# A change to a kernel

A Trainium2 kernel in raw Bass. Each change is traced through the code before it is run; then its result is given, and at the end why.

## The inputs

From the reference program:

~~~python
D_MODEL = 1024
BATCH = 1
SEQ = 512
DEPTH = 2
DEC_BATCH = 8
DEC_SEQ = 8
PAST_LEN = 1024
PAGE_SIZE = 128
HEAD_DIM = 64
SWA_WIDTH = D_MODEL // 2
N_Q_HEADS = SWA_WIDTH // HEAD_DIM
N_KV_HEADS = 2
Q_PER_KV = N_Q_HEADS // N_KV_HEADS
KV_WIDTH = N_KV_HEADS * HEAD_DIM
WINDOW = 128
ROPE_THETA = 500000.0
ROT_DIM = HEAD_DIM // 4
POOL_WINDOWS = (2, 4, 8, 16)
N_POOL_GROUPS = 4
POOL_WIDTH = D_MODEL // 4
POOL_GROUP = POOL_WIDTH // N_POOL_GROUPS
POOL_STATE = max(POOL_WINDOWS) - 1
N_MEM = 256
N_X_HEADS = 4
X_WIDTH = N_X_HEADS * HEAD_DIM
N_BRANCH = 3
IN_COLS = POOL_WIDTH + SWA_WIDTH + 2 * KV_WIDTH + X_WIDTH + N_BRANCH * D_MODEL
SPLITS = (POOL_WIDTH,
          POOL_WIDTH + SWA_WIDTH,
          POOL_WIDTH + SWA_WIDTH + KV_WIDTH,
          POOL_WIDTH + SWA_WIDTH + 2 * KV_WIDTH,
          POOL_WIDTH + SWA_WIDTH + 2 * KV_WIDTH + X_WIDTH)
D_FF = 256 * math.ceil(8 * D_MODEL / 3 / 256)
ALPHA = (2 * DEPTH) ** 0.25
BETA = (8 * DEPTH) ** -0.25
~~~

The reference program's inputs, by name, type and shape:

~~~text
x_prompt: float32 [1, 512, 1024]
x_sample: float32 [8, 8, 1024]
cache_swa_k: float32 [2, 8, 128, 2, 64]
cache_swa_v: float32 [2, 8, 128, 2, 64]
state_pool: float32 [2, 8, 15, 256]
cache_mem_k: float32 [2, 8, 256, 4, 64]
cache_mem_v: float32 [2, 8, 256, 4, 64]
mem_prompt: float32 [1, 256, 1024]
w_mem_k: float32 [2, 1024, 256]
w_mem_v: float32 [2, 1024, 256]
ffn1_w_gate: float32 [2, 1024, 2816]
ffn1_w_up: float32 [2, 1024, 2816]
ffn1_w_down: float32 [2, 2816, 1024]
ln1_g: float32 [2, 1024]
ln1_b: float32 [2, 1024]
w_in: float32 [2, 1024, 4352]
pool_mix: float32 [2, 4, 64, 64]
pool_scale: float32 [2, 256]
attn_sink: float32 [2, 8]
w_br_pool: float32 [2, 256, 1024]
w_br_swa: float32 [2, 512, 1024]
w_br_cross: float32 [2, 256, 1024]
w_o: float32 [2, 1024, 1024]
ln2_g: float32 [2, 1024]
ln2_b: float32 [2, 1024]
ffn2_w_gate: float32 [2, 1024, 2816]
ffn2_w_up: float32 [2, 1024, 2816]
ffn2_w_down: float32 [2, 2816, 1024]
ln3_g: float32 [2, 1024]
ln3_b: float32 [2, 1024]
~~~

## The kernel

This version passes the check below. Parts that the changes do not touch are left out, as marked.

~~~python
from contextlib import ExitStack
import concourse.bass as bass
from concourse import mybir
F32 = mybir.dt.float32
F32R = mybir.dt.float32r
ALU = mybir.AluOpType
ACT = mybir.ActivationFunctionType
AX = mybir.AxisListType
L = 2
P = 128
D = 1024
KC = D // P
T_PROMPT = 512
DEC_B, DEC_T = 8, 8
T = T_PROMPT + DEC_B * DEC_T
TH = T // 2
# ... lines 17 to 23 left out
N_GATE_EARLY = 12
ALPHA = (2 * 2) ** 0.25
LN_EPS = 1e-5
# ... lines 27 to 32 stand in the diff
Q_IN = 34
Q_GATES = 39
Q_MERGE = 45
Q_WO = 55
PAIRS = 93
# ... lines 38 to 64 left out
C_COS, C_SIN, C_ID, C_ROT, C_ONES = 0, T, 2 * T, 2 * T + P, 2 * T + 2 * P
# ... lines 66 to 75 left out
TMP = XP_P + DEC_B * XP_S
def build(nc, wblk, x0, mem0, cst_d, par_d, mks_d, mvs_d, kcs_d, vcs_d, sps_d,
          y_out, kT_out, v_out, poolp_out, pools_out, mk_out, mv_out, kc_out, vc_out):
    with ExitStack() as ctx:
        def sb(name, shape, dt=F32):
            return ctx.enter_context(nc.sbuf_tensor(name, [P] + shape, dt))
        def sem(name):
            return ctx.enter_context(nc.semaphore(name))
# ... lines 84 to 89 left out
        tmp = sb("tmp", [4, TMP])
# ... lines 91 to 93 left out
        eps = sb("eps", [1])
        prob1 = sb("prob1", [4 * 256])
# ... lines 96 to 116 left out
        parts = {}
        for name, n in (("q", 4 * T), ("k", T), ("v", 5 * P), ("xq", 2 * T), ("xpp", 2 * XP_P), ("xps", 2 * DEC_B * XP_S),
                        ("prob0", 4 * 256), ("pt", 2 * 512), ("qbd", DEC_B * 64), ("xbd", 2 * DEC_B * 32)):
            parts[name] = at(name, off, [n])
            off += (n * 4 + 31) // 32 * 32
        assert off <= MB + 2 * KC * T * 4
        q = parts["q"][:, :].rearrange("p (g t) -> p g t", g=4)
        k = parts["k"]
        v = parts["v"][:, :].rearrange("p (s c) -> p s c", s=5)
        xq = parts["xq"][:, :].rearrange("p (c t) -> p c t", c=2)
        xpp = parts["xpp"][:, :].rearrange("p (c t) -> p c t", c=2)
        xps = parts["xps"][:, :].rearrange("p (c b t) -> p c b t", c=2, b=DEC_B)
        pt = parts["pt"]
        prob = [parts["prob0"], prob1]
        qbd = parts["qbd"][:, :].rearrange("p (b r) -> p b r", b=DEC_B)
        xbd = parts["xbd"][:, :].rearrange("p (c b r) -> p c b r", c=2, b=DEC_B)
        pair = [ctx.enter_context(nc.psum_tensor(f"pair{i}", [P, 2, 512], F32)) for i in range(2)]
        S = ctx.enter_context(nc.psum_tensor("S", [P, 2, 512], F32))
        TP = ctx.enter_context(nc.psum_tensor("TP", [P, 2, 512], F32))
        ident = cst[:, C_ID:C_ID + P]
        rot = cst[:, C_ROT:C_ROT + P]
        ones = cst[:, C_ONES:C_ONES + P]
        def halves(t):
            return t[:, :, 0:TH]
        def two(ap):
            return ap.rearrange("p (h t) -> p h t", h=2)
        cst_in, mem_in, x_in, par_in = sem("cst_in"), sem("mem_in"), sem("x_in"), sem("par_in")
        raw_in = [sem("raw_in0"), sem("raw_in1")]
        mem_out, memkv_in = sem("mem_out"), sem("memkv_in")
        caches_in, values_in, state_in = sem("caches_in"), sem("values_in"), sem("state_in")
        stored, final_out = sem("stored"), sem("final_out")
        w_hi, w_lo = sem("w_hi"), sem("w_lo")
        blk_done = sem("blk_done")
        pair_free = [sem("pair_free0"), sem("pair_free1")]
        s_free, t_free = sem("s_free"), sem("t_free")
        x_hi = sem("x_hi")
        x_lo, x_lo_p = sem("x_lo"), sem("x_lo_p")
        x_full = sem("x_full")
# ... lines 155 to 162 stand in the diff
        tr_done, pt_half, pv_done, y_hi = sem("tr_done"), sem("pt_half"), sem("pv_done"), sem("y_hi")
        diff_ready, mix_done = sem("diff_ready"), sem("mix_done")
        merge_sum, merge_hi, merge_ready = sem("merge_sum"), sem("merge_hi"), sem("merge_ready")
        small_set = sem("small_set")
        block = ctx.enter_context(nc.Block())
        def pq(l, off):
            return l * PAIRS + (PAIR_MEM + off)
        def n_use(l, off):
            return l * USES + (U_MEM + off)
        def s_count(l, name):
# ... lines 173 to 182 stand in the diff
                return x_lo_p, l * (6 * m) + (n * 2 * m + h * m + BY_POOL.index(c) + 1)
            m = len(BY_DVE)
            return x_lo, l * (6 * m) + (n * 2 * m + h * m + BY_DVE.index(c) + 1)
# ... lines 186 to 193 stand in the diff
            return MERGED.index(mm)
        def score_view(t, kind):
            if kind == "swa_sample":
                if t is S:
# ... lines 198 to 226 left out
        def _(sp):
# ... lines 228 to 249 left out
            with sp.Fori(0, L) as l:
# ... lines 251 to 255 left out
                sp.wait_ge(x_full, x_full_count(l, 0))
# ... lines 257 to 296 left out
            sp.wait_ge(x_full, x_full_count(L, 0))
# ... lines 298 to 301 left out
        def _(act):
            act.sem_inc(pair_free[0], 1)
            act.sem_inc(pair_free[1], 1)
            act.sem_inc(s_free, 1)
            act.sem_inc(t_free, 1)
            act.sem_inc(x_full, 1)
            def round_w(qq, s, first=False):
                act.wait_ge(raw_in[s], (qq + 1) * 16)
                if not first:
                    act.wait_ge(blk_done, qq * 2 + s - 1)
                nc.scalar.activation(wh[:, s, :], raw[:, s, :], ACT.Copy).then_inc(w_hi, 1)
# ... lines 313 to 318 left out
            for h in range(2):
                for c in range(KC):
                    nc.scalar.activation(xh[:, c, half(h)], x[:, c, half(h)], ACT.Copy).then_inc(x_hi, 1)
            with act.Fori(0, L) as l:
                for what in range(2):
                    for s in range(2):
                        b = l * 4 + (2 * what + s)
                        act.wait_ge(blk_done, b + 1)
                        dst = mtmp[:, bass.ds(l, 1), :].rearrange("p o n -> p (o n)")
                        src = pair[s][:, 0, 0:N_MEM]
# ... lines 329 to 331 left out
                            nc.scalar.activation(
                                dst[:, 2 * N_MEM:].rearrange("p (j f) -> p j f", j=2)[:, :, s * P:(s + 1) * P],
                                src.rearrange("p (j f) -> p j f", j=2), ACT.Copy).then_inc(pair_free[s], 1)
# ... lines 335 to 340 stand in the diff
                    qq = pq(l, Q_GU[f]) + j
                    u = n_use(l, U_GU[f]) + j
                    act.wait_ge(blk_done, qq * 2 + 1)
                    act.wait_ge(pair_free[1], u + 1)
                    nc.scalar.activation(two(tmp[:, 0, 0:T]), halves(pair[0]), ACT.Silu).then_inc(pair_free[0], 1)
                    round_w(qq + 1, 0)
# ... lines 347 to 370 stand in the diff
                        b = par[:, P_LN + 16 * n + 8 + c:P_LN + 16 * n + 8 + c + 1]
                        last = nc.scalar.activation(xh[:, c, half(h)], x[:, c, half(h)], ACT.Identity, bias=b)
                        if c in BY_POOL:
# ... lines 374 to 379 stand in the diff
                layer_norm(l, 0, pq(l, Q_IN))
                prime(ACT.Exp)
                def in_blk(off, s):
                    act.wait_ge(blk_done, pq(l, Q_IN + off) * 2 + s + 1)
# ... lines 384 to 392 left out
                nc.scalar.activation(v[0:64, 4, :], pair[1][0:64, 1, 0:P], ACT.Copy).then_inc(pair_free[1], 1)
                round_w(pq(l, Q_IN + 3), 1)
                for c in range(2):
                    in_blk(3, c)
                    nc.scalar.activation(two(xq[:, c, :]), halves(pair[c]), ACT.Copy, scale=HD ** -0.5).then_inc(pair_free[c], 1)
                    round_w(pq(l, Q_IN + 4), c)
                def softmax_exp(i):
# ... lines 400 to 405 left out
                    for j in range(2 * na):
                        last = nc.scalar.activation(dst[:, j // 2, j % 2, f:], src[:, j // 2, j % 2, f:], ACT.Exp,
                                                    bias=small[:, j:j + 1], accum_out=small[:, 8 + j:9 + j])
                    if kind in ("cross", "cross_sample"):
                        last.then_inc(s_free, 1)
                        act.drain().then_inc(exp_done, 1)
                    else:
                        nc.scalar.activation(small[:, 16:20], small[:, 4:8], ACT.Exp).then_inc(exp_done, 1)
                def copy_pt(i):
                    kind = GROUPS[i][0]
                    act.wait_ge(tr_done, l * NG + i + 1)
                    if kind == "swa_sample":
                        nc.scalar.activation(pt[:, 0:512], TP[:, 0, :], ACT.Copy)
                        nc.scalar.activation(pt[0:64, 512:1024], TP[0:64, 1, :], ACT.Copy).then_inc(t_free, 1)
                    elif kind == "cross_sample":
                        nc.scalar.activation(pt[:, 0:512], TP[:, 0, :], ACT.Copy).then_inc(t_free, 1)
                    elif first_key(GROUPS[i]):
                        nc.scalar.activation(pt[:, 512:1024], TP[:, 1, :], ACT.Copy).then_inc(t_free, 1)
                    else:
                        nc.scalar.activation(pt[:, :].rearrange("p (a n) -> p a n", a=2), TP[:, :, :], ACT.Copy).then_inc(t_free, 1)
# ... lines 426 to 430 left out
                def pool_hi(c):
                    act.wait_ge(mix_done, l * 2 + c + 1)
                    nc.scalar.activation(two(yh[:, c, :]), halves(S), ACT.Copy, scale=par[:, P_SCALE + c:P_SCALE + c + 1]).then_inc(y_hi, 1)
                softmax_exp(0)
                for i in range(NG):
# ... lines 436 to 448 left out
                    else:
                        gi = i - 2
                        act.wait_ge(blk_done, pq(l, Q_GATES) * 2 + gi + 1)
# ... lines 452 to 456 left out
                with act.Fori(0, 2) as i:
                    for n, (what, mm) in enumerate(MERGE_STEPS):
                        qq = pq(l, Q_MERGE + n // 2) + i * 5
                        act.wait_ge(blk_done, qq * 2 + n % 2 + 1)
                        if what < 3:
                            m_old = i * 2 + (mm - 4)
                            act.wait_ge(merge_sum, l * 8 + i * 4 + (mm - 4) + 1)
                            nc.scalar.activation(two(gates[:, bass.ds((m_old * 3 + what) * T, T)]), halves(pair[n % 2]),
                                                 ACT.Tanh, scale=0.5).then_inc(pair_free[n % 2], 1)
                            round_w(qq + 1, n % 2)
                        else:
                            round_w(qq + 1, n % 2)
                            act.wait_ge(merge_sum, l * 8 + i * 4 + merge_order(mm) + 1)
# ... lines 470 to 478 stand in the diff
        @block.vector
        def _(dve):
            def rest_w(qq, s):
                dve.wait_ge(w_hi, qq * 2 + s + 1)
                nc.vector.tensor_tensor(wl[:, s, :], raw[:, s, :], wh[:, s, :].bitcast(F32), ALU.subtract).then_inc(w_lo, 1)
            nc.vector.memset(eps[:, :], LN_EPS)
# ... lines 485 to 487 left out
            nc.vector.tensor_tensor(meml[:, :, :], mem[:, :, :], memh[:, :, :].bitcast(F32), ALU.subtract).then_inc(mem_ready, 1)
            for s in range(2):
                rest_w(0, s)
            for h in range(2):
                for c in BY_DVE:
                    dve.wait_ge(x_hi, x_hi_count(0, 0, h, c))
                    nc.vector.tensor_tensor(xl[:, c, half(h)], x[:, c, half(h)], xh[:, c, half(h)].bitcast(F32),
                                            ALU.subtract).then_inc(x_lo, 1)
# ... lines 496 to 508 stand in the diff
                    qq = pq(l, Q_GU[f]) + j
                    u = n_use(l, U_GU[f]) + j
                    rest_w(qq + 1, 0)
                    dve.drain()
                    dve.wait_ge(blk_done, qq * 2 + 2)
                    dve.wait_ge(pair_free[0], u + 2)
                    nc.vector.scalar_tensor_tensor(out=two(tmp[:, 1, 0:T]), in0=two(tmp[:, 0, 0:T]), scalar=0.5,
                                                   in1=halves(pair[1]), op0=ALU.mult, op1=ALU.mult).then_inc(pair_free[1], 1)
                    rest_w(qq + 1, 1)
# ... lines 518 to 582 stand in the diff
                nc.vector.memset(qbd, 0.0)
                nc.vector.memset(xbd, 0.0)
                def rope(i):
                    dst = q[:, i, :] if i < 4 else k[:, :]
                    dve.drain()
                    dve.wait_ge(rot_done, l * 5 + i + 1)
                    nc.vector.tensor_tensor(dst, tmp[:, i % 2, 0:T], cst[:, C_COS:C_COS + T], ALU.mult)
                    nc.vector.tensor_tensor(two(prob[0][:, 0:T]), two(cst[:, C_SIN:C_SIN + T]), halves(S), ALU.mult).then_inc(s_free, 1)
                    dve.drain()
                    nc.vector.tensor_tensor(dst, dst, prob[0][:, 0:T], ALU.add).then_inc(rope_done, 1)
# ... lines 593 to 613 left out
                def softmax_max(i):
# ... lines 615 to 618 left out
                    if kind == "swa":
# ... lines 620 to 622 left out
                        last.then_inc(s_free, 1)
                    elif kind == "swa_sample":
# ... lines 625 to 629 left out
                        last.then_inc(s_free, 1)
                    masked = kind in ("swa", "swa_sample")
                    if masked:
                        dve.drain()
# ... lines 634 to 637 left out
                    if masked:
                        dve.drain()
                        if kind == "swa":
                            kv = GROUPS[i][2]
                            nc.vector.tensor_tensor(small[:, 0:4], small[:, 0:4], small[:, 32 + 4 * kv:36 + 4 * kv], ALU.min)
                            dve.drain()
# ... lines 644 to 650 left out
                def softmax_div(i):
# ... lines 652 to 655 left out
                    if kind in ("swa", "swa_sample"):
                        nc.vector.tensor_tensor(small[:, 8:12], small[:, 8:12], small[:, 16:20], ALU.add)
                        dve.drain()
                    nc.vector.reciprocal(small[:, 20:20 + nj], small[:, 8:8 + nj])
                    dve.drain()
# ... lines 661 to 667 left out
                def out_lo(i):
# ... lines 669 to 671 left out
                    last.then_inc(t_free, 1)
                def pool_lo(c):
                    dve.wait_ge(y_hi, l * (NG + 2) + 4 + 2 * c + 1)
                    nc.vector.scalar_tensor_tensor(out=two(yl[:, c, :]), in0=halves(S), scalar=par[:, P_SCALE + c:P_SCALE + c + 1],
                                                   in1=two(yh[:, c, :]).bitcast(F32), op0=ALU.mult, op1=ALU.subtract).then_inc(s_free, 1)
# ... lines 677 to 687 left out
                with dve.Fori(0, 2) as i:
                    for n, (what, mm) in enumerate(MERGE_STEPS):
                        qq = pq(l, Q_MERGE + n // 2) + i * 5
                        rest_w(qq + 1, n % 2)
                        if what == 3:
# ... lines 693 to 696 left out
                            dve.wait_ge(blk_done, qq * 2 + n % 2 + 1)
# ... lines 698 to 702 left out
                            for (b, ps, freed), out in zip(((2, pair[n % 2], pair_free[n % 2]), (0, S, s_free), (1, TP, t_free)), part):
                                g = gates[:, bass.ds((gslot + b) * T, T)]
                                nc.vector.scalar_tensor_tensor(out=two(out), in0=two(g), scalar=1.0, in1=halves(ps),
                                                               op0=ALU.add, op1=ALU.mult).then_inc(freed, 1)
                            dve.drain()
                            nc.vector.tensor_tensor(acc, acc, part[1], ALU.add)
                            dve.drain()
                            nc.vector.tensor_tensor(acc, acc, part[2], ALU.add).then_inc(merge_sum, 1)
# ... lines 711 to 727 stand in the diff
                for h in range(2):
                    for c in BY_POOL:
                        pool.wait_ge(x_hi, x_hi_count(l, n + 1, h, c))
                        nc.gpsimd.tensor_tensor(xl[:, c, half(h)], x[:, c, half(h)], xh[:, c, half(h)].bitcast(F32),
                                                ALU.subtract).then_inc(x_lo_p, 1)
                for h in range(2):
                    for c in BY_DVE:
                        b = par[:, P_LN + 16 * n + 8 + c:P_LN + 16 * n + 8 + c + 1]
# ... lines 736 to 741 stand in the diff
                            tmp[:, t, XP_P:TMP].rearrange("p (b t) -> p b t", b=DEC_B))
                src = (xpp[:, c, :].unsqueeze(1), xps[:, c, :, :])
# ... lines 744 to 746 left out
                for step in range(2 if c == 0 else 4):
# ... lines 748 to 752 left out
                    pool.drain()
# ... lines 754 to 756 left out
            for h in range(2):
                for c in BY_POOL:
                    pool.wait_ge(x_hi, x_hi_count(0, 0, h, c))
                    nc.gpsimd.tensor_tensor(xl[:, c, half(h)], x[:, c, half(h)], xh[:, c, half(h)].bitcast(F32),
# ... lines 761 to 766 stand in the diff
                pool.wait_ge(state_in, l * 32 + 32)
                for c in range(2):
                    pool.wait_ge(pair_free[c], n_use(l, U_IN + 4) + 2)
                    bufs = windows(c, 2, 3)
                    dp = tmp[:, c, 0:T_PROMPT]
                    ds_ = tmp[:, c, T_PROMPT:T].rearrange("p (b t) -> p b t", b=DEC_B)
# ... lines 773 to 778 left out
                    pool.drain()
                    for h in range(2):
                        a = slice(h * 64, h * 64 + 64)
                        wp, _ = bufs[h]
                        nc.gpsimd.tensor_tensor(dp[a, 0:16], wp[a, 0, POOL_STATE:POOL_STATE + 16],
                                                cst[a, C_TAB + 16 * c:C_TAB + 16 * c + 16], ALU.mult)
                    pool.drain()
# ... lines 786 to 792 stand in the diff
            def mm3(out, wt, xt, kk, nk, halves=(0, 1)):
                for h in halves:
                    nc.tensor.matmul(out(h), wt[0], xt[0](h), start=(kk == 0), stop=False)
                for h in halves:
                    nc.tensor.matmul(out(h), wt[0], xt[1](h), start=False, stop=False)
                for h in halves:
                    last = nc.tensor.matmul(out(h), wt[1], xt[0](h), start=False, stop=(kk == nk - 1))
# ... lines 800 to 808 left out
            def project(l, qq, s, u, halfway=None):
# ... lines 810 to 814 left out
                last.then_inc(blk_done, 1)
            def project_first(l, n, qq, u):
                begin(qq, 0, u)
                begin(qq, 1, u)
                for h in range(2):
                    for c in range(KC):
                        pe.wait_ge(*x_split(l, n, h, c))
                        for s in range(2):
                            last = mm3(lambda h: pair[s][:, h, 0:TH], wt(s, c), (xs(xh, c), xs(xl, c)), c, KC, (h,))
                            if h == 1 and c == KC - 1:
                                last.then_inc(blk_done, 1)
            pe.wait_ge(mem_ready, 1)
            with pe.Fori(0, L) as l:
                for s in range(2):
# ... lines 829 to 832 left out
                    last.then_inc(blk_done, 1)
                for s in range(2):
                    begin(l * 2 + 1, s, l * 2 + 1)
                    for j in range(2):
                        js = slice(j * P, (j + 1) * P)
                        for c in range(KC):
                            w2 = wt(s, c)
# ... lines 840 to 857 stand in the diff
                        if h == 0:
                            begin(qq, s, u)
                        for c in range(tiles):
# ... lines 861 to 873 stand in the diff
                    for s in range(2):
# ... lines 875 to 881 stand in the diff
                        begin(qq, nb % 2)
                        pe.wait_ge(h_split, l * (2 * FC) + (f * FC + min(8 * n + 8, FC)))
                        if n == 0:
# ... lines 885 to 893 stand in the diff
                down(3, 1, range(1))
                finish_halves(l, 2 * f, pq(l, Q_DOWN[f] + 11),
                              [(1, 8, hidden, 8, FC, None), (1, 6, hidden, 16, FC, None)])
            pe.wait_ge(cst_in, 16)
            with pe.Fori(0, L) as l:
                ffn(l, 0)
                def rotate(i):
                    pe.wait_ge(pair_free[i % 2], n_use(l, U_IN + i // 2) + 2)
                    pe.wait_ge(s_free, s_count(l, ("rot", i)) + 1)
# ... lines 903 to 905 left out
                def scores(i):
                    g = GROUPS[i]
                    pe.wait_ge(s_free, s_count(l, ("scores", i)) + 1)
# ... lines 909 to 939 left out
                def transposes(i):
                    g = GROUPS[i]
                    pe.wait_ge(prob_ready, l * NG + i + 1)
                    pe.wait_ge(t_free, t_count(l, ("tr", i)) + 1)
# ... lines 944 to 1017 left out
                last.then_inc(blk_done, 1)
# ... lines 1019 to 1035 left out
                with pe.Fori(0, 2) as i:
                    for n, (what, mm) in enumerate(MERGE_STEPS):
# ... lines 1038 to 1046 left out
                        for dst, tiles in (pool, cross, swa) if n == 0 else (cross, pool, swa):
                            if n == 0 and dst is pair[s]:
                                pe.wait_ge(t_free, t_count(l, ("pv", NG - 1)) + 2)
                            if dst is S:
                                pe.wait_ge(s_free, l * NS + (S_USE[("merge", o)] + 1) + i * 4)
                            if dst is TP:
                                pe.wait_ge(t_free, l * NT + (T_USE[("merge", o)] + 1) + i * 4)
                            for j, c in enumerate(tiles):
                                last = mm3(lambda h: dst[:, h, 0:TH], wt(s, c), (xs(yh, c), xs(yl, c)), j, len(tiles))
                        last.then_inc(blk_done, 1)
# ... lines 1057 to 1060 left out
                for s, n in turns:
                    if n == 0:
                        begin(pq(l, Q_WO), s, n_use(l, U_WO))
                    if s == 0:
                        pe.wait_ge(merge_ready, l * 8 + n + 1)
# ... lines 1066 to 1075 stand in the diff
                              [(s, KC, merged, 0, KC, n_use(l, U_WO + 3)) for s in range(2)])
                ffn(l, 1)
def _tiles(w, cols, np):
    return w[:, cols].reshape(-1, P, P).transpose(1, 0, 2).reshape(P, -1)
def pack_weights(a, np):
    perm = np.array([(kv * 4 + g) * HD + d for g in range(4) for kv in range(2) for d in range(HD)])
    blocks = []
# ... lines 1083 to 1208 left out
~~~

## The check

Each version is built for the chip and then run in the instruction-level simulator with its race detector on. The run must end, and the outputs must be finite and agree with the reference within bounds. A version can fail by a data race, a semaphore race, a deadlock, NaN or inf, wrong values, a read of memory that it has not written, or a refusal by the build. The simulator fills memory that was never written with NaN and refuses most reads of bytes that still belong to an earlier tile.

## Change 1, to the kernel above

~~~diff
--- before.py
+++ after.py
@@ -27,6 +27,8 @@
 NEG = -1.0e30
 BY_POOL = (1, 3, 5, 6)
 BY_DVE = tuple(c for c in range(KC) if c not in BY_POOL)
+TAIL = ((7,), (6, 7), (7,))
+N_SUMMED = sum(KC - len(t) for t in TAIL)
 PAIR_MEM = 4
 Q_GU = {0: 0, 1: 59}
 Q_DOWN = {0: 22, 1: 81}
@@ -155,8 +157,12 @@
         mem_hi, mem_ready = sem("mem_hi"), sem("mem_ready")
         h_hi, h_split = sem("h_hi"), sem("h_split")
         half_done = sem("half_done")
-        sum_ready, mean_done, cent = sem("sum_ready"), sem("mean_done"), sem("cent")
-        sq_ready, sq_used, std_ready, normed = sem("sq_ready"), sem("sq_used"), sem("std_ready"), sem("normed")
+        first_ready, pivot_done = sem("first_ready"), sem("pivot_done")
+        shifted, sq_ready, summed = sem("shifted"), sem("sq_ready"), sem("summed")
+        tail_ready, tail_sq = sem("tail_ready"), sem("tail_sq")
+        mean_done, var_done = sem("mean_done"), sem("var_done")
+        dsq_ready, var_ready, std_ready = sem("dsq_ready"), sem("var_ready"), sem("std_ready")
+        normed = sem("normed")
         qraw_ready, rot_done, rope_done = sem("qraw_ready"), sem("rot_done"), sem("rope_done")
         qbd_ready, xbd_ready = sem("qbd_ready"), sem("xbd_ready")
         scores_done, max_ready, exp_done, prob_ready = sem("scores_done"), sem("max_ready"), sem("exp_done"), sem("prob_ready")
@@ -173,10 +179,15 @@
             return l * NS + S_USE[name]
         def t_count(l, name):
             return l * NT + T_USE[name]
+        VAR1_AT = 3
         def x_hi_count(l, n, h, c):
             return l * (3 * 2 * KC) + (n * 2 * KC + h * KC + c + 1)
         def norm_count(l, n, h, c):
             return l * (3 * 2 * KC) + (n * 2 * KC + h * KC + c + 1)
+        def chunk_count(l, n, m):
+            return l * N_SUMMED + (sum(KC - len(TAIL[j]) for j in range(n)) + 1) + m
+        def half_count(l, n, h):
+            return l * 6 + (2 * n + h + 1)
         def x_split(l, n, h, c):
             if c in BY_POOL:
                 m = len(BY_POOL)
@@ -186,8 +197,8 @@
         def x_full_count(l, n):
             m = 2 * len(BY_DVE)
             return l * (3 * m) + (n * m + 1)
-        def squares(h, c):
-            return tmp[:, c % 2, half(c // 2 % 2)]
+        def squares(m):
+            return tmp[:, (1, 3)[m % 2], 0:T]
         def half(h):
             return slice(h * TH, (h + 1) * TH)
         def merge_order(mm):
@@ -335,6 +346,12 @@
                         round_w(l * 2 + (what + 1), s)
             def prime(function):
                 nc.scalar.activation(small[:, 60:61], small[:, 61:62], function)
+            def square(l, n, m, odd, wait=True):
+                act.wait_ge(shifted, chunk_count(l, n, m))
+                if wait:
+                    act.wait_ge(summed, chunk_count(l, n, m) - 2)
+                xm = x[:, bass.ds(m, 1), :].rearrange("p o t -> p (o t)")
+                nc.scalar.activation(squares(odd), xm, ACT.Square).then_inc(sq_ready, 1)
             def ffn(l, f):
                 prime(ACT.Silu)
                 with act.Fori(0, FC) as j:
@@ -347,24 +364,38 @@
                     round_w(qq + 1, 1)
                     act.wait_ge(pair_free[1], u + 2)
                     nc.scalar.activation(Hh[:, bass.ds(j * T, T)], tmp[:, 1, 0:T], ACT.Copy).then_inc(h_hi, 1)
-                with act.Fori(0, 11) as i:
-                    for s in range(2):
-                        round_w(pq(l, Q_DOWN[f]) + i + 1, s)
+                def down(i, steps, peeled):
+                    for nb in steps:
+                        round_w(pq(l, Q_DOWN[f] + nb // 2) + i * 3 + 1, nb % 2)
+                        if nb == 1 and peeled != 0:
+                            square(l, 2 * f, i * 2 - 1, 1)
+                        if nb == 4:
+                            square(l, 2 * f, i * 2, 0, wait=peeled != 0)
+                down(0, range(6), 0)
+                with act.Fori(1, 3) as i:
+                    down(i, range(6), None)
+                down(3, range(4), 3)
+                square(l, 2 * f, 6, 0)
             def layer_norm(l, n, nxt):
                 prime(ACT.Sqrt)
-                for h in range(2):
-                    for c in range(KC):
-                        act.wait_ge(cent, norm_count(l, n, h, c))
-                        if h == 1 or c >= 4:
-                            act.wait_ge(sq_used, norm_count(l, n, h, c - 4))
-                        nc.scalar.activation(squares(h, c), x[:, c, half(h)], ACT.Square).then_inc(sq_ready, 1)
-                        if h == 0 and c == 3:
-                            round_w(nxt, 0)
-                    if h == 0:
-                        round_w(nxt, 1)
-                    act.wait_ge(sq_used, norm_count(l, n, h, KC - 1))
-                    nc.scalar.activation(tmp[:, 3, half(h)], S[:, h, 0:TH], ACT.Sqrt,
-                                         bias=eps[:, 0:1]).then_inc((std_ready, s_free)[h], 1)
+                def tail_squares(h):
+                    act.wait_ge(tail_ready, half_count(l, n, h))
+                    for m in TAIL[n]:
+                        last = nc.scalar.activation(squares(m)[:, half(h)], x[:, m, half(h)], ACT.Square)
+                    last.then_inc(tail_sq, 1)
+                def offset_square(h):
+                    act.wait_ge(var_done, half_count(l, n, h))
+                    nc.scalar.activation(tmp[:, 1, half(h)], TP[:, h, 0:TH], ACT.Square).then_inc(dsq_ready, 1)
+                def std(h):
+                    act.wait_ge(var_ready, half_count(l, n, h))
+                    nc.scalar.activation(tmp[:, 3, half(h)], tmp[:, 3, half(h)], ACT.Sqrt, bias=eps[:, 0:1]).then_inc(std_ready, 1)
+                tail_squares(0)
+                offset_square(0)
+                round_w(nxt, 0)
+                std(0)
+                round_w(nxt, 1)
+                tail_squares(1)
+                offset_square(1)
                 for h in range(2):
                     for c in range(KC):
                         act.wait_ge(normed, norm_count(l, n, h, c))
@@ -374,6 +405,8 @@
                             act.drain()
                             last = nc.scalar.activation(x[:, c, half(h)], x[:, c, half(h)], ACT.Identity, bias=b)
                         last.then_inc(x_hi, 1)
+                        if h == 0 and c == VAR1_AT:
+                            std(1)
             with act.Fori(0, L) as l:
                 ffn(l, 0)
                 act.wait_ge(par_in, l * 16 + 16)
@@ -470,9 +503,12 @@
                             m = i * 2 + mm
                             nc.scalar.activation(mgh[:, bass.ds(m * T, T)], tmp[:, merge_order(mm) % 2, 0:T],
                                                  ACT.Copy).then_inc(merge_hi, 1)
-                with act.Fori(0, 3) as i:
-                    for s in range(2):
-                        round_w(pq(l, Q_WO) + i + 1, s)
+                for b in range(6):
+                    round_w(pq(l, Q_WO + 1 + b // 2), b % 2)
+                    if b >= 2:
+                        square(l, 1, b - 2, b % 2, wait=b >= 4)
+                square(l, 1, 4, 0)
+                square(l, 1, 5, 1)
                 layer_norm(l, 1, pq(l, Q_GU[1]))
                 ffn(l, 1)
                 layer_norm(l, 2, pq(l, PAIRS))
@@ -496,13 +532,23 @@
             with dve.Fori(1, PAIR_MEM + 1) as i:
                 for s in range(2):
                     rest_w(i, s)
-            def add_residual(m, s, x_whole):
-                xm = x[:, bass.ds(m, 1), :].rearrange("p o t -> p (o t)")
-                dve.wait_ge(x_full, x_whole)
-                nc.vector.scalar_tensor_tensor(out=two(xm), in0=two(xm), scalar=ALPHA, in1=halves(pair[s]),
+            def chunk(m):
+                return x[:, bass.ds(m, 1), :].rearrange("p o t -> p (o t)")
+            def add_residual(l, n, m, s, first=False):
+                dve.wait_ge(x_full, x_full_count(l, n))
+                nc.vector.scalar_tensor_tensor(out=two(chunk(m)), in0=two(chunk(m)), scalar=ALPHA, in1=halves(pair[s]),
                                                op0=ALU.mult, op1=ALU.add).then_inc(pair_free[s], 1)
-                dve.drain()
-                nc.vector.tensor_tensor(tmp[:, 2, 0:T], tmp[:, 2, 0:T], xm, ALU.add)
+                d = dve.drain()
+                if first:
+                    d.then_inc(first_ready, 1)
+            def shift(l, n, m, first=False):
+                if first:
+                    dve.wait_ge(pivot_done, l * 3 + (n + 1))
+                nc.vector.scalar_tensor_tensor(out=two(chunk(m)), in0=halves(TP), scalar=-float(KC), in1=two(chunk(m)),
+                                               op0=ALU.mult, op1=ALU.add).then_inc(shifted, 1)
+            def zero_sums():
+                nc.vector.memset(tmp[:, 2, 0:T], 0.0)
+                nc.vector.memset(tmp[:, 0, 0:T], 0.0)
                 dve.drain()
             def ffn(l, f):
                 with dve.Fori(0, FC) as j:
@@ -518,65 +564,89 @@
                     dve.wait_ge(h_hi, l * (2 * FC) + (f * FC + 1) + j)
                     hj = bass.ds(j * T, T)
                     nc.vector.tensor_tensor(Hl[:, hj], tmp[:, 1, 0:T], Hh[:, hj].bitcast(F32), ALU.subtract).then_inc(h_split, 1)
-                nc.vector.memset(tmp[:, 2, 0:T], 0.0)
-                dve.drain()
-                def down(i, steps):
-                    for n in steps:
-                        qq = pq(l, Q_DOWN[f] + n // 2) + i * 3
-                        rest_w(qq + 1, n % 2)
-                        if n % 3 == 2:
-                            dve.wait_ge(blk_done, qq * 2 + n % 2 + 1)
-                            add_residual(i * 2 + n // 3, n // 3, x_full_count(l, 2 * f))
-                with dve.Fori(0, 3) as i:
+                zero_sums()
+                def down(i, steps, peeled=None):
+                    for nb in steps:
+                        qq = pq(l, Q_DOWN[f] + nb // 2) + i * 3
+                        rest_w(qq + 1, nb % 2)
+                        if nb == 3 and peeled == 0:
+                            shift(l, 2 * f, 0, first=True)
+                        if nb % 3 == 2:
+                            m = i * 2 + nb // 3
+                            dve.wait_ge(blk_done, qq * 2 + nb % 2 + 1)
+                            first = peeled == 0 and nb == 2
+                            add_residual(l, 2 * f, m, nb // 3, first)
+                            if not first:
+                                shift(l, 2 * f, m)
+                down(0, range(6), 0)
+                with dve.Fori(1, 3) as i:
                     down(i, range(6))
                 down(3, range(4))
             def layer_norm(l, n, nxt, tail):
-                def residual(h):
-                    for m, s in tail:
+                parts = list(zip(TAIL[n], tail))
+                def finish_sum(h):
+                    for m, s in parts:
                         xm = x[:, m, half(h)]
                         last = nc.vector.scalar_tensor_tensor(out=xm, in0=xm, scalar=ALPHA, in1=pair[s][:, h, 0:TH],
                                                               op0=ALU.mult, op1=ALU.add)
                         if h == 1:
                             last.then_inc(pair_free[s], 1)
-                        dve.drain()
-                        nc.vector.tensor_tensor(tmp[:, 2, half(h)], tmp[:, 2, half(h)], xm, ALU.add)
-                    dve.drain().then_inc(sum_ready, 1)
-                def center(h):
-                    dve.wait_ge(mean_done, l * 6 + (2 * n + h + 1))
-                    for c in range(KC):
-                        nc.vector.tensor_tensor(x[:, c, half(h)], x[:, c, half(h)], TP[:, h, 0:TH], ALU.subtract).then_inc(cent, 1)
+                    dve.drain()
+                    for m, s in parts:
+                        xm = x[:, m, half(h)]
+                        last = nc.vector.scalar_tensor_tensor(out=xm, in0=TP[:, h, 0:TH], scalar=-float(KC), in1=xm,
+                                                              op0=ALU.mult, op1=ALU.add)
+                    last.then_inc(tail_ready, 1)
+                def center(h, chunks):
+                    for c in chunks:
+                        last = nc.vector.tensor_tensor(x[:, c, half(h)], x[:, c, half(h)], TP[:, h, 0:TH], ALU.subtract)
+                    return last
+                def variance(h):
+                    dve.wait_ge(dsq_ready, half_count(l, n, h))
+                    nc.vector.tensor_tensor(tmp[:, 3, half(h)], S[:, h, 0:TH], tmp[:, 1, half(h)], ALU.subtract)
+                    d = dve.drain()
+                    d.then_inc(var_ready, 1)
+                    if h == 1:
+                        dve.drain().then_inc(s_free, 1)
                 def scale(h):
-                    nc.vector.reciprocal(tmp[:, 3, half(h)], tmp[:, 3, half(h)])
-                    dve.drain()
                     for c in range(KC + 1):
                         if c < KC:
                             g = par[:, P_LN + 16 * n + c:P_LN + 16 * n + c + 1]
                             xc = x[:, c, half(h)]
                             nc.vector.scalar_tensor_tensor(out=xc, in0=xc, scalar=g, in1=tmp[:, 3, half(h)],
                                                            op0=ALU.mult, op1=ALU.mult).then_inc(normed, 1)
+                        if h == 0 and c == VAR1_AT:
+                            variance(1)
                         if c - 1 in BY_DVE:
                             b = par[:, P_LN + 16 * n + 8 + c - 1:P_LN + 16 * n + 8 + c]
                             dve.wait_ge(x_hi, x_hi_count(l, n + 1, h, c - 1))
                             nc.vector.scalar_tensor_tensor(out=xl[:, c - 1, half(h)], in0=x[:, c - 1, half(h)], scalar=b,
                                                            in1=xh[:, c - 1, half(h)].bitcast(F32), op0=ALU.add,
                                                            op1=ALU.subtract).then_inc(x_lo, 1)
+                def reciprocal(h):
+                    dve.wait_ge(std_ready, half_count(l, n, h))
+                    nc.vector.reciprocal(tmp[:, 3, half(h)], tmp[:, 3, half(h)])
+                    dve.drain()
                 dve.wait_ge(half_done, l * 3 + (n + 1))
-                residual(0)
-                center(0)
+                finish_sum(0)
+                dve.wait_ge(mean_done, half_count(l, n, 0))
+                center(0, range(3))
+                variance(0)
+                center(0, range(3, KC))
                 rest_w(nxt, 0)
+                reciprocal(0)
                 dve.wait_ge(blk_done, nxt * 2)
-                residual(1)
-                center(1)
-                dve.drain().then_inc(t_free, 1)
+                finish_sum(1)
                 rest_w(nxt, 1)
-                dve.wait_ge(std_ready, l * 3 + (n + 1))
                 scale(0)
-                dve.wait_ge(s_free, s_count(l, f"var{n}") + 2)
+                dve.wait_ge(mean_done, half_count(l, n, 1))
+                center(1, range(KC)).then_inc(t_free, 1)
+                reciprocal(1)
                 scale(1)
             with dve.Fori(0, L) as l:
                 ffn(l, 0)
                 dve.wait_ge(par_in, l * 16 + 16)
-                layer_norm(l, 0, pq(l, Q_IN), [(7, 1)])
+                layer_norm(l, 0, pq(l, Q_IN), (1,))
                 nc.vector.tensor_scalar(par[:, P_SCALE:P_SCALE + 2], par[:, P_SCALE:P_SCALE + 2], 0.5, None, ALU.mult)
                 nc.vector.tensor_scalar(small[:, 32:41], par[:, P_SINK:P_SINK + 9], -1.0, None, ALU.mult)
                 nc.vector.memset(xpp[:, :, 0:POOL_STATE], 0.0)
@@ -711,17 +781,18 @@
                             dve.wait_ge(merge_hi, l * 8 + i * 4 + o + 1)
                             mt = bass.ds(m * T, T)
                             nc.vector.tensor_tensor(mgl[:, mt], acc, mgh[:, mt].bitcast(F32), ALU.subtract).then_inc(merge_ready, 1)
-                nc.vector.memset(tmp[:, 2, 0:T], 0.0)
-                dve.drain()
-                with dve.Fori(0, 3) as i:
-                    for s in range(2):
-                        qq = pq(l, Q_WO) + i
-                        rest_w(qq + 1, s)
-                        dve.wait_ge(blk_done, qq * 2 + s + 1)
-                        add_residual(i * 2 + s, s, x_full_count(l, 1))
-                layer_norm(l, 1, pq(l, Q_GU[1]), [(6, 0), (7, 1)])
+                zero_sums()
+                for m in range(6):
+                    rest_w(pq(l, Q_WO + 1 + m // 2), m % 2)
+                    dve.wait_ge(blk_done, pq(l, Q_WO + m // 2) * 2 + m % 2 + 1)
+                    add_residual(l, 1, m, m % 2, first=m == 0)
+                    if m == 1:
+                        shift(l, 1, 0, first=True)
+                    if m > 0:
+                        shift(l, 1, m)
+                layer_norm(l, 1, pq(l, Q_GU[1]), (0, 1))
                 ffn(l, 1)
-                layer_norm(l, 2, pq(l, PAIRS), [(7, 1)])
+                layer_norm(l, 2, pq(l, PAIRS), (1,))
         @block.gpsimd
         def _(pool):
             def finish_norm(l, n):
@@ -736,6 +807,13 @@
                         pool.wait_ge(*x_split(l, n + 1, h, c))
                         nc.gpsimd.tensor_tensor(x[:, c, half(h)], x[:, c, half(h)], b.to_broadcast([P, TH]),
                                                 ALU.add).then_inc(x_full, 1)
+            def sums(l, n):
+                for m in range(KC - len(TAIL[n])):
+                    pool.drain()
+                    pool.wait_ge(shifted, chunk_count(l, n, m))
+                    nc.gpsimd.tensor_tensor(tmp[:, 2, 0:T], tmp[:, 2, 0:T], x[:, m, :], ALU.add)
+                    pool.wait_ge(sq_ready, chunk_count(l, n, m))
+                    nc.gpsimd.tensor_tensor(tmp[:, 0, 0:T], tmp[:, 0, 0:T], squares(m), ALU.add).then_inc(summed, 1)
             def windows(c, t0, t1):
                 def view(t):
                     return (tmp[:, t, 0:XP_P].unsqueeze(1),
@@ -761,6 +839,7 @@
                                             ALU.subtract).then_inc(x_lo_p, 1)
             pool.wait_ge(cst_in, 16)
             with pool.Fori(0, L) as l:
+                sums(l, 0)
                 pool.wait_ge(par_in, l * 16 + 16)
                 finish_norm(l, 0)
                 pool.wait_ge(rope_done, l * 5 + 5)
@@ -786,7 +865,9 @@
                     nc.gpsimd.tensor_tensor(dp, dp, xpp[:, c, POOL_STATE:XP_P], ALU.subtract)
                     nc.gpsimd.tensor_tensor(ds_, ds_, xps[:, c, :, POOL_STATE:XP_S], ALU.subtract)
                     pool.drain().then_inc(diff_ready, 1)
+                sums(l, 1)
                 finish_norm(l, 1)
+                sums(l, 2)
                 finish_norm(l, 2)
         @block.tensor
         def _(pe):
@@ -840,18 +921,27 @@
                             last = mm3(lambda h: pair[s][:, 0, js], (memh[:, c, js], meml[:, c, js]),
                                        (lambda h: w2[0], lambda h: w2[1]), c, KC, (0,))
                     last.then_inc(blk_done, 1)
+            def pivot(l, n):
+                pe.wait_ge(first_ready, l * 3 + (n + 1))
+                pe.wait_ge(t_free, t_count(l, f"mean{n}") + 1)
+                for h in range(2):
+                    last = nc.tensor.matmul(TP[:, h, 0:TH], ones, x[:, 0, half(h)], start=True, stop=True)
+                last.then_inc(pivot_done, 1)
             def mean(l, n, h):
-                pe.wait_ge(sum_ready, l * 6 + (2 * n + h + 1))
-                if h == 0:
-                    pe.wait_ge(t_free, t_count(l, f"mean{n}") + 1)
-                nc.tensor.matmul(TP[:, h, 0:TH], ones, tmp[:, 2, half(h)], start=True, stop=True).then_inc(mean_done, 1)
-            def variance(l, n, h):
+                pe.wait_ge(summed, chunk_count(l, n, KC - len(TAIL[n]) - 1))
+                pe.wait_ge(tail_ready, half_count(l, n, h))
+                nc.tensor.matmul(TP[:, h, 0:TH], ones, tmp[:, 2, half(h)], start=True, stop=False)
+                for m in TAIL[n]:
+                    last = nc.tensor.matmul(TP[:, h, 0:TH], ones, x[:, m, half(h)], start=False, stop=(m == KC - 1))
+                last.then_inc(mean_done, 1)
+            def mean_square(l, n, h):
                 if h == 0:
                     pe.wait_ge(s_free, s_count(l, f"var{n}") + 1)
-                for c in range(KC):
-                    pe.wait_ge(sq_ready, norm_count(l, n, h, c))
-                    nc.tensor.matmul(S[:, h, 0:TH], ones, squares(h, c), start=(c == 0),
-                                     stop=(c == KC - 1)).then_inc(sq_used, 1)
+                pe.wait_ge(tail_sq, half_count(l, n, h))
+                nc.tensor.matmul(S[:, h, 0:TH], ones, tmp[:, 0, half(h)], start=True, stop=False)
+                for m in TAIL[n]:
+                    last = nc.tensor.matmul(S[:, h, 0:TH], ones, squares(m)[:, half(h)], start=False, stop=(m == KC - 1))
+                last.then_inc(var_done, 1)
             def finish_halves(l, n, qq, parts):
                 for h in range(2):
                     for s, (p, tiles, moving, k0, nk, u) in enumerate(parts):
@@ -861,13 +951,14 @@
                             last = mm3(lambda h: pair[p][:, h, 0:TH], wt(s, c), moving(k0 + c), k0 + c, nk, (h,))
                             if h == 1 and s == 0 and c == 4:
                                 mean(l, n, 0)
+                            if h == 1 and s == 0 and c == 6:
+                                mean_square(l, n, 0)
                         if h == 1:
                             last.then_inc(blk_done, 1)
                         elif s == 1:
                             last.then_inc(half_done, 1)
-                variance(l, n, 0)
                 mean(l, n, 1)
-                variance(l, n, 1)
+                mean_square(l, n, 1)
             def ffn(l, f):
                 project_first(l, 2 * f, pq(l, Q_GU[f]), n_use(l, U_GU[f]))
                 with pe.Fori(1, FC) as j:
@@ -875,7 +966,7 @@
                         project(l, pq(l, Q_GU[f]) + j, s, n_use(l, U_GU[f]) + j)
                 def hidden(kk):
                     return [lambda h, t=t: t[:, kk * T + h * TH:kk * T + (h + 1) * TH] for t in (Hh, Hl)]
-                def down(i, m, blocks):
+                def down(i, m, blocks, pivot_in=False):
                     for n in blocks:
                         nb = 3 * m + n
                         qq = pq(l, Q_DOWN[f] + nb // 2) + i * 3
@@ -885,9 +976,13 @@
                             pe.wait_ge(pair_free[m], n_use(l, U_DOWN[f]) + i + 1)
                         for c in range(8 if n < 2 else 6):
                             kk = 8 * n + c
+                            if pivot_in and kk == 4:
+                                pivot(l, 2 * f)
                             last = mm3(lambda h: pair[m][:, h, 0:TH], wt(nb % 2, c), hidden(kk), kk, FC)
                         last.then_inc(blk_done, 1)
-                with pe.Fori(0, 3) as i:
+                down(0, 0, range(3))
+                down(0, 1, range(3), pivot_in=True)
+                with pe.Fori(1, 3) as i:
                     for m in range(2):
                         down(i, m, range(3))
                 down(3, 0, range(3))
@@ -1066,10 +1161,12 @@
                     last = mm3(lambda h: pair[s][:, h, 0:TH], wt(s, MERGED[n]), merged(MERGED[n]), n, KC)
                     if n == KC - 1:
                         last.then_inc(blk_done, 1)
-                with pe.Fori(1, 3) as i:
+                for i in range(1, 3):
                     for s in range(2):
                         begin(pq(l, Q_WO) + i, s, n_use(l, U_WO) + i)
                         for c in range(KC):
+                            if (i, s, c) == (1, 0, KC // 2):
+                                pivot(l, 1)
                             last = mm3(lambda h: pair[s][:, h, 0:TH], wt(s, c), merged(c), c, KC)
                         last.then_inc(blk_done, 1)
                 finish_halves(l, 1, pq(l, Q_WO + 3),
~~~

### Trace

1. The diff, hunk by hunk.
- Constants: adds `TAIL = ((7,), (6, 7), (7,))` and `N_SUMMED` = 7+6+7 = 20.
- Semaphores: the old norm set is replaced by `first_ready`, `pivot_done`, `shifted`, `sq_ready`, `summed`, `tail_ready`, `tail_sq`, `mean_done`, `var_done`, `dsq_ready`, `var_ready`, `std_ready`, `normed`.
- Helpers: `chunk_count`, `half_count`; `squares(m)` is now tmp slot 1 for even m and slot 3 for odd m, columns 0:T.
- ACT: `square` inside `down` and the WO steps; `tail_squares`, `offset_square` and `std` in `layer_norm`.
- DVE: `zero_sums` on tmp slots 0 and 2; `shift` reads TP; `finish_sum`, `center`, `variance`, `reciprocal`; different places for t_free and s_free.
- Pool: `sums` reads x and the square slots, and adds into tmp 2 and tmp 0.
- PE: `pivot` into TP; `mean` and `mean_square` accumulate a sum and a tail into TP and S; the first down trip is peeled and the WO loop is unrolled.

2. Counts. `chunk_count(0,0,m)` is m+1, `chunk_count(0,1,0)` is 8, `chunk_count(0,2,0)` is 14, and `chunk_count(1,0,0)` is 21. Seven, six and seven increments of each of `shifted`, `sq_ready` and `summed` match these. In `down`, DVE shifts chunk 0 at nb=3, chunk 1 at nb=5, chunks 2 and 3 in trip 1, 4 and 5 in trip 2, and 6 in the final `range(4)`. ACT squares 0 at nb=4, 1 and 2 in trip 1, 3 and 4 in trip 2, then 5 and 6. The counts close.

3. Can the pivot block? PE reaches `pivot_in and kk == 4` in trip 0, block nb=3. It needs `first_ready`, posted by the drain after chunk 0's residual at nb=2. DVE has already run `rest_w` for nb=3, then waits for `pivot_done`. ACT runs its `round_w` at nb=4 before `square(...,0)`, which needs `shifted` 1. The weights of block 3 were split before any of these waits. For WO, DVE runs `rest_w` at m=1, adds residual 1 only after `blk_done` for that block, then shifts. PE puts the pivot in the next pair's block, i=1, s=0, c=4. DVE at m=1 waits for `pivot_done`, and that block's weights were split by `rest_w` at m=0. No cycle there.

4. Value. The code uses `ones` both for the mean over 8 chunks and for the pivot, so `-float(KC)` times TP is minus the mean of chunk 0. A shift common to all chunks cancels in the norm. Tail chunks get the same shift in `finish_sum`, since PE overwrites `TP[:,h]` only after `tail_ready` for h. Each h is a separate 2 KiB bank, so `mean(0)` leaves the pivot in h=1. The first matmul has start=True and the rest False, so they accumulate. The algebra S − mean² is sound.

5. Ends of the norm. `offset_square(h)` overwrites tmp 1 in half h after `var_done`, so after PE's read of square 6. DVE writes tmp 3 after `dsq_ready`, so after PE's read of square 7. `std(1)` on ACT stands after chunk 3 of half 0. DVE posts `variance(1)` after scaling chunk 3, and until then waits only for x_hi of chunks up to 2. That closes without a cycle. `t_free` and `s_free` each still get one increment per norm.

6. Reuse of the square slots in the chunk loop. ACT writes, Pool reads:
`nc.gpsimd.tensor_tensor(tmp[:, 0, 0:T], tmp[:, 0, 0:T], squares(m), ALU.add).then_inc(summed, 1)`.
The guard is `act.wait_ge(summed, chunk_count(l, n, m) - 2)`, meaning chunk m−2 has been read. For l=0, n=0: m=2 waits for 1, m=5 for 4, m=6 for 5. Slot 1 at m=6 was last used by m=4, whose sum raises `summed` to 5. This closes. The first uses with wait=False come after `zero_sums`, through `shifted`, and DVE's last read of tmp 1 precedes that.

7. Reuse by the tail. For n=0, `TAIL[0]` is (7,), so `squares(7)` is slot 3. ACT runs:
`act.wait_ge(tail_ready, half_count(l, n, h))`, then `nc.scalar.activation(squares(m)[:, half(h)], x[:, m, half(h)], ACT.Square)`.
This writes tmp slot 3, columns 0:TH. The slot's previous reader is Pool at m=5, which reads columns 0:T and raises `summed` to 6. ACT's last wait on `summed` was for 5, at m=6. Does `tail_ready` imply `summed` ≥ 6?

8. Follow `tail_ready` backwards for h=0. DVE posts it at the end of `finish_sum(0)`. DVE waits there for `half_done`, and earlier for `blk_done`, `w_hi`, `x_full` and `pivot_done`; it never waits for `summed`. PE posts `half_done` in `finish_halves` at h=0, s=1. PE's only wait on `summed` is in `mean`, first called at `h == 1 and s == 0 and c == 4`, later in PE's program than `half_done`. `summed` is a new semaphore, so an omitted unchanged line cannot wait for it. While in `sums`, Pool posts nothing but `summed`; its next semaphore work is in `finish_norm`, gated by x_hi from later ACT work. Thus no chain runs from Pool's read of square 5 to ACT's write.

9. Could `sq_ready` order them? It orders ACT's write of square 5 before Pool's read, the other direction. Pool's queue does not hold ACT. The architecture overview of the Trainium skill says that engines run in parallel and synchronize only through semaphores, so program distance is no order. The accesses overlap in tmp 3, columns 0:TH, on all partitions, and one is a write.

10. The same in n=1. `TAIL[1]` is (6, 7), so slots 1 and 3 are rewritten. Pool's last readers are m=4 and m=5, raising `summed` to 12 and 13. ACT's last waits are `square(l, 1, 4, 0)` for 10 and `square(l, 1, 5, 1)` for 11. Both tail writes are unordered with Pool. `n=2` repeats n=0.

11. Half 1. `tail_squares(1)` follows `offset_square(0)`, which waits for `var_done`. PE posts that after `mean(0)` has waited for all sums. So half 1 is ordered, and only half 0 is exposed. Pool's reads of x are likewise ordered before `center`, because `mean_done` follows PE's wait on `summed`.

12. Weighing. Waits and increments agree, the arithmetic holds, and no cycle was found. The missing edge exists on every schedule, in the first norm of the first layer: Pool's read of `squares(5)` against ACT's write of `squares(7)`, half 0. Even if Pool finishes first in simulated time, a detector based on ordering has no wait to join them. The forecast is a data race in SBUF.

Verdict before the run: it fails with a data race (chance of passing: 7 in 100).

### Result

The version failed with a data race.

~~~text
RaceCondition: Single-core race (core 0)
WRITE(tmp) without proper synchronization with prior op READ(tmp) which is Pool instruction #25, but this WRITE is only synchronized with Pool instructions through #23.
Prior Instruction I-3859 :  PL TensorTensor wait:S[sq_ready]>=R[Pool_tmp_3854] out=[dt.float32@tmp_set:[[2844, 128], [1, 576]]] in=[dt.float32@tmp_set:[[2844, 128], [1, 576]], dt.float32@tmp_set+2133:[[2844, 128], [1, 576]]] op=AluOpType.add  update:S[summed]++1
Current Instruction I-743 : ACT Activation wait:S[tail_ready]>=R[Activation_tmp_740] out=[dt.float32@tmp_set+2133:[[2844, 128], [1, 288]]] in=[dt.float32@x_set+4032:[[4608, 128], [1, 288]], 0, 1, 0] func=ActivationFunctionType.Square  update:S[tail_sq]++1
~~~

## Trying a fix

Steps 7 and 8 found it: Pool I-3859 (#25) reads `squares(5)`, offset 2133, while ACT I-743 writes `squares(7)` after `tail_ready`; Pool order reaches only #23. Step 10 adds n=1. One wait in `tail_squares(0)` for the norm's last `summed` supplies every missing edge.

~~~diff
--- before.py
+++ after.py
@@ -380,4 +380,6 @@
                 prime(ACT.Sqrt)
                 def tail_squares(h):
+                    if h == 0:
+                        act.wait_ge(summed, chunk_count(l, n, KC - len(TAIL[n]) - 1))
                     act.wait_ge(tail_ready, half_count(l, n, h))
                     for m in TAIL[n]:
~~~

In layer 0 the new waits are for 7, 13 and 20, covering Pool's last readers of slots 1 and 3. Pool needs only `shifted` and `sq_ready`, whose final increments precede this wait, so no cycle arises. No increment or space total changes, and half 1 stays ordered through `var_done`. The remaining risk is a later fault that the first race hid, or one in left-out lines; a pass is likely. Chance of passing: 85 in 100.

The patched version failed with a data race.

~~~text
PsumBankConflict: PSUM bank conflict (core 0): Activation READ(TP) and the earlier DVE READ(TP) both use PSUM bank 6, partitions 0-31, and nothing orders them: the earlier instruction is DVE instruction #152 and engine Activation is only synchronized with DVE instructions through #149. Two engines may not access one 2048-byte PSUM bank within the same 32-partition quadrant at the same time, reads included and whether or not their bytes overlap (here partitions 0-127 on DVE and 0-127 on Activation): the bank is one single-ported RAM per partition and the hardware does not arbitrate. On trn2 the NEFF runs to completion and NRT reports TRAINIUM_NC_ERROR_TYPE_PSUM_COLLISION (NRT_EXEC_COMPLETED_WITH_ERR, code 1004), a colliding read can return corrupted data and a colliding Activation or DVE write is mostly dropped; measured for every pairing of a PE write, an Activation read or write and a DVE read or write in one block, clean across quadrants and across banks. Order the two with a semaphore wait, or put them on different banks. (neuron-cc's scheduler fences such pairs, in a pass concour
~~~

### A second try, on top of the first

The first fault is gone; a second one that it hid shows. DVE and Activation both read the half-0 bank of TP, called bank 6 in the message, over partitions 0-127. After `mean_done`, DVE runs `center(0, range(3))`, likely ending at #152. Activation's `offset_square(0)` reads the same bank after `var_done`. Its order with DVE comes through `tail_ready`, likely #149, posted before those three reads. `dsq_ready` protects only the centering after `variance(0)`. The change's early `center(0, range(3))` set it off. A repair must put all centering on one side of the Activation read. Moving the three chunks behind `variance(0)` uses the existing `dsq_ready` wait and adds no semaphore. Half 1 already centers after `variance(1)`. The message is cut at its end, in the compiler remark.

~~~diff
--- before.py
+++ after.py
@@ -633,7 +633,6 @@
                 finish_sum(0)
                 dve.wait_ge(mean_done, half_count(l, n, 0))
-                center(0, range(3))
                 variance(0)
-                center(0, range(3, KC))
+                center(0, range(KC))
                 rest_w(nxt, 0)
                 reciprocal(0)
~~~

`offset_square(0)` now finishes before DVE reads that bank again, and half 1 has the same order already. `dsq_ready` depends on PE sums and Activation squares, never on centering, so no cycle arises. The counts are unchanged, and `variance(0)` touches neither x nor TP, so the values stay the same. The final `center(1)` still posts `t_free` after both Activation reads. A further hidden conflict remains possible; a pass is likely. Chance of passing: 86 in 100.

The patched version passed the check.

The runs bear out both causes, and the last patch cures the second fault; the patched version was not run on a chip. No run tested the centering hunk alone. It gives up centering chunks 0 to 2 of half 0 before `variance(0)`. "supplies every missing edge" holds only for the squares. "must put all centering on one side" is false: three chunks could precede the Activation read, given a wait.

## Why change 1 failed

A slot that another engine reads may be rewritten only when a wait, direct or through other engines, covers its last read. Before the change, `sq_used` at c − 4 gave that, and no Activation line of the norm read TP; the PSUM page of the Trainium skill makes two engines' reads of one bank and quadrant at the same time a collision. On a chip a late Pool could add the square of chunk 7 in place of chunk 5; that corruption is not run.

The trace in hindsight. Steps 7 and 8 decided it, and their conclusion holds without the left-out lines. One detail of step 8 is false: in n=0 Pool's next semaphore work after `sums` is the wait on `par_in`, not `finish_norm`. That wait posts nothing, so still no chain arises. Step 4 takes the value held in `ones`, which is not printed, from its use for the mean; the old norm, which passes, uses it the same way.

Step 5 is false where it says DVE before `variance(1)` "waits only for x_hi of chunks up to 2". That call precedes the check of c−1=2, and chunk 1 belongs to `BY_POOL`, so only chunk 0 is waited for. Its conclusion of no cycle stands. Its "so after PE's read of square 6" is true only of n=1: in n=0 and n=2 Pool reads that square, and PE's wait on `summed` in `mean`, before `var_done`, gives the order.

The trace missed that `center(0, range(3))` and `offset_square(0)` both read `TP[:, 0, 0:TH]` with no order. The run after the first try showed it, and the patched version orders the two. The first message bears out step 12: it calls the Pool read a prior operation and still reports the missing order.

To carry over. When a two-slot scratch rotation in a loop is followed by a tail that reuses the slots, recount the last reader's increment against the writer's last wait; a guard of "index minus 2" does not cover the final two reads. When a second engine starts to read a PSUM bank in a quadrant that a first engine reads, order it against the first engine's reads too.
